# A change to a kernel

A Trainium2 kernel in raw Bass. Each change is traced through the code before it is run; then its result is given, and at the end why.

## The inputs

From the reference program:

~~~python
D_MODEL = 1024
BATCH = 1
SEQ = 256
DEPTH = 2
GRID_W = 64
CTX_LEN = 256
HEAD_DIM = 64
A_HEADS = 4
A_VDIM = 2 * HEAD_DIM
A_WIDTH = A_HEADS * A_VDIM
B_HEADS = 8
B_KV_HEADS = 2
B_REP = B_HEADS // B_KV_HEADS
B_WIDTH = B_HEADS * HEAD_DIM
A_Q_COLS = A_HEADS * 2 * HEAD_DIM
A_K_COLS = A_HEADS * 2 * HEAD_DIM
A_V_COLS = A_WIDTH
B_Q_COLS = B_HEADS * HEAD_DIM
B_K_COLS = B_KV_HEADS * HEAD_DIM
B_V_COLS = B_KV_HEADS * HEAD_DIM
IN_COLS = A_Q_COLS + A_K_COLS + A_V_COLS + B_Q_COLS + B_K_COLS + B_V_COLS
IN_SPLITS = (A_Q_COLS,
             A_Q_COLS + A_K_COLS,
             A_Q_COLS + A_K_COLS + A_V_COLS,
             A_Q_COLS + A_K_COLS + A_V_COLS + B_Q_COLS,
             A_Q_COLS + A_K_COLS + A_V_COLS + B_Q_COLS + B_K_COLS)
MIX_WIDTH = A_WIDTH + B_WIDTH
CONV_WIDTH = 3
MLP_HIDDEN = 4 * D_MODEL
ROPE_THETA = 10000.0
ROPE_FREQS = HEAD_DIM // 4
Q_BLOCK = 128
N_EVEN = (DEPTH + 1) // 2
N_ODD = DEPTH // 2
N_MOD = 6
EPS = 1e-6
DEPTH_2 = 1
def setup_inputs(seed=0):
    out = dict(first_inputs(seed))
    for name, value in second_inputs(seed + 1).items():
        if name != "x":
            out[name + "_2"] = value
    return out
def setup_inputs(seed=0):
    import zlib
    import numpy as np
    out = dict(_drawn_inputs(seed))
    spreads = {}
    factors = {'diff_lambda': 8.0,
     'diff_subln_g': 8.0,
     'q_norm_g': 8.0,
     'k_norm_g': 8.0,
     'conv_b': 8.0,
     'moba_q_gain_2': 5.832,
     'moba_k_gain_2': 4.59,
     'ffn_norm_g_2': 8.0,
     'peer_w_q_2': 3.982,
     'peer_sub_keys_2': 3.956,
     'peer_u_2': 4.364,
     'peer_v_2': 3.966}
    for name, (base, spread) in spreads.items():
        noise = np.random.default_rng([zlib.crc32(name.encode()), seed]).standard_normal(out[name].shape)
        drawn = base * np.exp(spread * noise) if base else spread * noise
        out[name] = __import__('jax').numpy.asarray(drawn.astype(out[name].dtype))
    for name, factor in factors.items():
        out[name] = (out[name] * factor).astype(out[name].dtype)
    return out
~~~

## The kernel

This version passes the check below. Parts that the changes do not touch are left out, as marked.

~~~python
from contextlib import ExitStack, contextmanager
import numpy as np
import concourse.bass as bass
from concourse import mybir
F32 = mybir.dt.float32
F32R = mybir.dt.float32r
U32 = mybir.dt.uint32
ALU = mybir.AluOpType
ACT = mybir.ActivationFunctionType
AX_X = mybir.AxisListType.X
P = 128
T = 256
D = 1024
KC = D // P
RING = 4
TRIP = 8
UNIT = 1024
ALPHA = 4.0 ** 0.25
LAM_INIT = 0.2
EPS = 1e-6
# ... lines 21 to 23 left out
TOPK = 16
# ... lines 25 to 29 left out
HOT_BANKS = 3
# ... lines 31 to 50 stand in the diff
FIRST_UNIT = {}
N_UNITS = 0
# ... lines 53 to 62 stand in the diff
SPLIT_IN_SLOT = [sum(IS_SPLIT[v] for v in range(_u % RING, _u + 1, RING)) for _u in range(N_UNITS)]
PARAM = {}
N_PARAM = 0
for _name, _n in (("c", 16), ("ada_b0", 48), ("ada_b1", 48), ("ln_g", 32), ("ln_b", 32), ("mix_g", 8),
                  ("ffn_g", 8), ("conv_w", 24), ("conv_b", 8), ("subln_g", 1), ("qn_g", 1), ("kn_g", 1),
                  ("mq_g", 1), ("mk_g", 1)):
    PARAM[_name] = N_PARAM
# ... lines 70 to 84 stand in the diff
FIRST_ORDER = (0, 4, 1, 5, 2, 6, 3, 7)
# ... lines 86 to 93 stand in the diff
    return 4 * min(GROUPS, -(-4 * (k + 1) // 5))
EARLY_BANKS = (4, 5, 0, 1)
A_MAPS = 2 * 4
MAPS = A_MAPS + 2 * 8
HEADS_AT = 15
# ... lines 99 to 102 left out
    def add(self, k=1):
        self.n += k
        return self.now()
    def now(self):
        return self.n if self.i is None else self.i * self.per + self.n
@contextmanager
def rolled(eng, trips, counts):
    was = {c: c.n for c, _ in counts}
    with eng.Fori(0, trips) as i:
# ... lines 112 to 114 left out
        for c, per in counts:
# ... lines 116 to 123 stand in the diff
            t = ctx.enter_context(nc.sbuf_tensor(name, shape, dt))
            at[name] = nc.sbuf_base - 4 * int(np.prod(shape[1:]))
            return t
        def rounded(name, like, shape, skip=0):
            return nc.alloc_sbuf_tensor_at(name, shape, F32R, offset=at[like] + 4 * skip)
        def sem(name):
            return ctx.enter_context(nc.semaphore(name))
# ... lines 131 to 133 left out
        late = sb("late", [P, 4096])
        resid = sb("resid", [P, 2, D])
        h = sb("h", [P, KC, T])
        par = sb("par", [P, N_PARAM])
# ... lines 138 to 144 stand in the diff
        ring_lo = rounded("ring_lo", "ring", [P, RING, UNIT])
# ... lines 146 to 153 left out
        def param(name, k=0, n=1):
            a = PARAM[name] + k
            return par[:, a:a + n]
        def const(name, n=P):
            return cst[:, CONST[name]:CONST[name] + n]
        def area(at, *shape):
            size = int(np.prod(shape))
            a = arena[:, at:at + size]
            if len(shape) == 2:
                a = a.rearrange("p (a b) -> p a b", b=shape[1])
            if len(shape) == 3:
                a = a.rearrange("p (a b c) -> p a b c", b=shape[1], c=shape[2])
            return a
        g_rows = [area(19456, 2, D), area(25600, 2, D)]
# ... lines 168 to 170 left out
        sq = area(23552, KC, T)
# ... lines 172 to 177 left out
        vare = area(29696, 2, 512)
# ... lines 179 to 213 left out
        QUARTER = 3 * N_EXP * T // 4
# ... lines 215 to 221 stand in the diff
        lamb = late[:, 3464:3720].rearrange("p (a n) -> p a n", a=4)
# ... lines 223 to 244 left out
        ps = ctx.enter_context(nc.psum_tensor("ps", [P, 8, 512], F32))
# ... lines 246 to 257 left out
        units_begun = sem("units_begun")
        full = [sem(f"full{b}") for b in range(8)]
        emptied = [sem(f"emptied{b}") for b in range(8)]
        params_in = sem("params_in")
# ... lines 262 to 269 stand in the diff
        h_act = sem("h_act")
        gate_rows_in = [sem(f"gate_rows_in{l}") for l in range(2)]
# ... lines 272 to 284 left out
        squared = sem("squared")
        var_ready = sem("var_ready")
        std_ready = sem("std_ready")
        centred = sem("centred")
        qk_ready = sem("qk_ready")
# ... lines 290 to 301 left out
        row_ready = sem("row_ready")
# ... lines 303 to 317 left out
        def unit_hi(act, u, i=None):
            s = u % RING
            act.wait_ge(landed[s], at_trip(i, 16 * TRIP // RING, 16 * (u // RING + 1)))
            act.activation(ring_hi[:, s, :], ring[:, s, :], ACT.Copy).then_inc(hi_ready, 1)
        def unit_lo(eng, u, i=None):
            s = u % RING
            eng.wait_ge(hi_ready, at_trip(i, TRIP, SPLIT_NO[u]))
            eng.tensor_tensor(ring_lo[:, s, :], ring[:, s, :], ring_hi[:, s, :],
                              ALU.subtract).then_inc(lo_ready[s], 1)
        block = ctx.enter_context(nc.Block())
        @block.tensor
        def _(pe):
            fills = [Count() for _ in range(8)]
            n_squared = Count()
            def start_fill(b):
                if fills[b].i is not None:
                    assert fills[b].n > 0
                if fills[b].n:
                    pe.wait_ge(emptied[b], fills[b].now())
# ... lines 337 to 340 left out
            def split_unit(u, i=None):
                pe.wait_ge(hi_ready, at_trip(i, TRIP, SPLIT_NO[u]))
                return ring_hi[:, u % RING, :], ring_lo[:, u % RING, :]
            def wait_unit_lo(u, i=None):
                pe.wait_ge(lo_ready[u % RING], at_trip(i, TRIP // RING, SPLIT_IN_SLOT[u]))
# ... lines 346 to 488 left out
            for g in range(EARLY_ADA // 4):
# ... lines 490 to 492 left out
                else:
# ... lines 494 to 537 stand in the diff
                one(6, const("rot_2d"), rope_s[t % 2].rearrange("p a b -> p (a b)")[:, 0:n], ps[:, 6, 0:n])
            def head_squares(t):
                pe.wait_ge(squared, n_squared.add())
# ... lines 541 to 561 left out
            def projections():
                for n, (t, half) in enumerate(PROJ_TILES):
# ... lines 564 to 567 left out
                    k_tile(PROJ_UNIT[n], lambda kc: hcat[:, kc, T if pair else 0:2 * T], 4 + t % 2, at=T * half,
                           done=tile_done(n) is not None)
                    if tile_done(n) is not None:
                        if t >= 1:
                            rotate(t - 1)
                        if 1 <= t <= 3:
# ... lines 574 to 581 stand in the diff
                    n = 13 + k4
                    w = unit(PROJ_UNIT[n])
                    for k2 in range(2):
                        kc = 2 * k4 + k2
                        for tt in range(4):
                            m = pe.matmul(ps[:, tt, :], hcat[:, kc, tt * P:(tt + 1) * P], w[:, k2 * 512:(k2 + 1) * 512],
                                          start=kc == 0, stop=kc == KC - 1)
                            if k2 == 0 and tt == 0:
                                m.then_inc(units_begun, 1)
                            elif kc == KC - 1:
# ... lines 592 to 599 stand in the diff
                start_fill(6)
                for tt in range(4):
                    for kc in range(KC):
                        m = pe.matmul(ps[:, 6, tt * P:(tt + 1) * P], hcat[:, kc, tt * P:(tt + 1) * P],
                                      w[:, kc * P:(kc + 1) * P], start=kc == 0, stop=kc == KC - 1)
                        if tt == 0 and kc == 0:
# ... lines 606 to 613 stand in the diff
                for k4 in range(4):
                    w_hi, w_lo = split_unit(u + k4)
# ... lines 616 to 632 left out
            def attention(n_maps, scores, keys_of, at_t, values, early=None, late_part=None):
                for m in range(n_maps + 2):
# ... lines 635 to 651 left out
                    if late_part is not None:
# ... lines 653 to 661 stand in the diff
# ... lines 662 to 678 left out
            def values_b(hd):
# ... lines 680 to 686 left out
# ... lines 687 to 692 stand in the diff
# ... lines 693 to 699 left out
            for m in range(MAPS + 3):
                if m < A_MAPS:
# ... lines 702 to 711 stand in the diff
                    pe.wait_ge(emptied[5], fills[5].now())
# ... lines 713 to 716 left out
                if 2 <= m < MAPS + 2:
# ... lines 718 to 720 left out
                    for kt in range(4):
                        t = pe.transpose(ps[:, b, kt * P:(kt + 1) * P], attn[:, m % 2, kt * P:(kt + 1) * P],
# ... lines 723 to 729 stand in the diff
# ... lines 730 to 732 left out
            def out_rows(stage, x_hi, x_lo, order, ready_at):
# ... lines 734 to 737 left out
# ... lines 738 to 745 stand in the diff
            out_rows("attn_out", mix_hi, mix_lo, MIX_ORDER, lambda kc: MIX_TILES_AT[kc])
            n_hid = Count()
            def mlp(l):
                u0 = FIRST_UNIT[f"mlp{l}"]
# ... lines 750 to 752 left out
                def down_up(j, i=None):
                    wait_hi, wait_lo = hid_waits()
                    rows_unit(u0 + 4 + 2 * j, hid_hi[:, j % 4, :], hid_lo[:, j % 4, :], wait_hi, wait_lo, i, first=j == 0)
# ... lines 756 to 777 left out
            h_tiles("conv_in", 8, h_hi_1)
            with rolled(pe, 2, [(fills[4], 4), (fills[5], 4)]) as i:
                for n in range(8, 16):
                    h_tile(FIRST_UNIT["conv_in"] + n, h_hi_1, 4 + n % 2, i)
# ... lines 782 to 950 left out
        def _(act):
            drains = {4: Count(), 5: Count()}
            steps = Count()
            act.dma_start(par[:, :], params).then_inc(params_in, 16)
            for dst, src in ((relb[0:32, :], rel_bias), (oneh[0:32, :], onehot), (dmask[0:8, :], dist_mask),
                             (lamb, lam_in), (cst[:, :], consts), (h[:, :, :], x_t), (z, ctx_t)):
                act.dma_start(dst, src).then_inc(inputs, 16)
# ... lines 958 to 965 stand in the diff
                act.wait_ge(full[b], drains[b].add())
                act.activation(dst, ps[:, b, 0:n], func, **kw).then_inc(emptied[b], 1)
            for g in range(EARLY_ADA // 4):
                act.wait_ge(full[EARLY_BANKS[g]], 1)
                act.activation(early_row[0:2, g, :], ps[0:2, EARLY_BANKS[g], :], ACT.Copy).then_inc(
# ... lines 971 to 974 left out
            def roots(n, k=1):
                for _ in range(k):
                    act.wait_ge(var_ready, n_var.add())
                    s = (n_var.n - 1) % 2
                    act.activation(vare[:, s, 0:n], vare[:, s, 0:n], ACT.Sqrt).then_inc(std_ready, 1)
            act.wait_ge(mod_cols, 1)
            for c, src in enumerate((h, z)):
                for kc in range(4, KC):
                    m = act.activation(hcat[:, kc, (1 - c) * T:(2 - c) * T], src[:, kc, :], ACT.Identity,
                                       scale=sc1p[:, kc, c:c + 1], bias=mod[0][:, SH1 + kc, c:c + 1])
# ... lines 985 to 1000 stand in the diff
                    drains[b].add()
                    if t <= 2:
                        act.wait_ge(full[b], drains[b].now())
                        act.activation(sq[:, 2 * t:2 * t + 2, :].rearrange("p a b -> p (a b)"), ps[:, b, :],
# ... lines 1005 to 1015 stand in the diff
# ... lines 1016 to 1030 left out
            def exp_b(m):
                c = m % 4
                act.activation(ps[:, c, :], ps[:, c, :], ACT.Exp, bias=nmax[:, c:c + 1], scale=SCALE,
                               accum_out=sums[:, c:c + 1]).then_inc(exp_ready, 1)
            def evac_ab(k, b):
                hd, qt = divmod(k, 2)
                act.activation(attn_t[:, hd % 2, :, qt * P:(qt + 1) * P],
                               ps[:, b, :].rearrange("p (a b) -> p a b", a=4), ACT.Copy).then_inc(emptied[b], 1)
            for m in range(MAPS + 2):
                if m < MAPS:
                    act.wait_ge(nmax_ready, n_nmax.add())
                    if m < A_MAPS:
# ... lines 1043 to 1054 stand in the diff
                    act.dma_start(bias, toeplitz).then_inc(bias_in, 16)
                    act.dma_start(resid[:, :, :], x_rows.rearrange("t p d -> p t d")).then_inc(x_rows_in, 16)
# ... lines 1057 to 1071 stand in the diff
            def deviation(tt):
# ... lines 1073 to 1142 left out
            def mlp(l):
                u0 = FIRST_UNIT[f"mlp{l}"]
                def hidden(j):
                    b = 4 + j % 2
                    act.wait_ge(full[b], drains[b].add())
                    act.activation(hid[:, j % 4, :], ps[:, b, 0:T], ACT.Relu).then_inc(emptied[b], 1)
# ... lines 1149 to 1154 stand in the diff
                with rolled(act, 7, [(drains[4], 2), (drains[5], 2)]) as i:
# ... lines 1156 to 1279 left out
        def _(dve):
            steps = Count()
            reads = {b: Count() for b in (0, 1, 2, 3, 6, 7)}
            def step(ins):
                ins.then_inc(dve_step, 1)
                steps.add()
            def settle():
                dve.wait_ge(dve_step, steps.now())
            def filled(b):
                dve.wait_ge(full[b], reads[b].add())
# ... lines 1290 to 1300 left out
            dve.wait_ge(act_step, 1)
# ... lines 1302 to 1309 stand in the diff
                                  par[:, bass.ds(PARAM[f"ada_b{l}"] + at, 4)].unsqueeze(2).broadcast_to([P, 4, 2]),
                                  ALU.add).then_inc(emptied[bank], 1)
            for g in range(EARLY_ADA // 4):
# ... lines 1313 to 1342 stand in the diff
            for c, src in enumerate((h, z)):
# ... lines 1344 to 1350 left out
            dve.tensor_tensor(rowbuf[0:8, :], rowbuf[0:8, :], dmask[0:8, :], ALU.add).then_inc(row_ready, 1)
            dve.wait_ge(row_ready, 1)
# ... lines 1353 to 1362 left out
            def variance(b, n=512):
                k = n_rstd.add()
                filled(b)
                dve.tensor_scalar(vare[:, (k - 1) % 2, 0:n], ps[:, b, 0:n], EPS, None, ALU.add).then_inc(var_ready, 1)
                dve.wait_ge(var_ready, k)
                dve.sem_inc(emptied[b], 1)
                return k
# ... lines 1370 to 1423 left out
            def scale_heads(t):
# ... lines 1425 to 1427 left out
# ... lines 1428 to 1433 stand in the diff
# ... lines 1434 to 1441 left out
                if n == 7:
                    inverse_root(heads, 24)
                    dve.sem_inc(rstd_ready, 1)
# ... lines 1445 to 1450 left out
# ... lines 1451 to 1462 stand in the diff
            dve.sem_inc(qk_ready, 1)
# ... lines 1464 to 1526 left out
            def norm_o(f):
# ... lines 1528 to 1533 left out
                dve.sem_inc(emptied[6], 1)
            for m in range(MAPS + 3):
                if m < A_MAPS:
# ... lines 1537 to 1545 stand in the diff
                if 1 <= m <= A_MAPS:
# ... lines 1547 to 1554 stand in the diff
# ... lines 1555 to 1557 left out
# ... lines 1558 to 1568 stand in the diff
# ... lines 1569 to 1686 left out
            def split_hidden(u0):
                def hidden(j):
                    dve.wait_ge(hid_ready, n_hid.add())
                    dve.tensor_copy(hid_hi[:, j % 4, :], hid2[:, j % 4, :]).then_inc(hid_hi_ready, 1)
                    dve.wait_ge(hid_hi_ready, n_hid.now())
                    dve.tensor_tensor(hid_lo[:, j % 4, :], hid2[:, j % 4, :], hid_hi[:, j % 4, :],
                                      ALU.subtract).then_inc(hid_lo_ready, 1)
# ... lines 1694 to 1699 stand in the diff
                        unit_lo(dve, u0 + 2 * j, i)
                hidden(31)
                unit_lo(dve, u0 + 62)
# ... lines 1703 to 1711 stand in the diff
# ... lines 1712 to 1716 left out
            for kc in range(KC):
# ... lines 1718 to 1740 left out
# ... lines 1741 to 1747 stand in the diff
# ... lines 1748 to 1883 left out
            step(dve.tensor_copy(iota16_ps, const("iota16", TOPK)))
# ... lines 1885 to 1949 left out
            dve.tensor_copy(iota_ps, const("iota")).then_inc(iota_ready, 1)
# ... lines 1951 to 2007 left out
        def _(pool):
            def units_lo(stage, trips, which=range(TRIP)):
                with pool.Fori(0, trips) as i:
# ... lines 2011 to 2019 stand in the diff
# ... lines 2020 to 2088 left out
        def _(sp):
# ... lines 2090 to 2093 left out
            with sp.Fori(1, N_UNITS // RING) as r:
                for s in range(RING):
                    sp.wait_ge(units_begun, r * RING + (s + 2 - RING))
                    load(r * RING + s, s)
            for v in range(N_UNITS // RING * RING, N_UNITS):
                sp.wait_ge(units_begun, v + 2 - RING)
# ... lines 2100 to 2103 left out
def _constants():
    c = np.zeros((P, N_CONST), np.float32)
# ... lines 2106 to 2112 stand in the diff
    def rotation(half):
        r = np.zeros((HEAD, HEAD))
        first = f % (2 * half) < half
        r[f[first], f[first] + half] = -1.0
        r[f[~first], f[~first] - half] = 1.0
# ... lines 2118 to 2124 stand in the diff
    t = np.arange(T)
# ... lines 2126 to 2129 left out
    put("cos_2d", np.tile(np.cos(ang), (2, 1)))
    put("sin_2d", np.tile(np.sin(ang), (2, 1)))
    half = HEAD // 2
    inv = np.float32(10000.0) ** (-np.arange(half, dtype=np.float32) / half)
    ang = (t[None].astype(np.float32) * inv[f % half][:, None]).astype(np.float32)
    put("cos_1d", np.tile(np.cos(ang), (2, 1)))
    put("sin_1d", np.tile(np.sin(ang), (2, 1)))
# ... lines 2137 to 2149 left out
    onehot = (np.arange(32)[:, None] == bucket[None]).astype(np.float32)
    mask = np.where(dist < 0, np.float32(MASKED), np.float32(0.0))
    return onehot, np.tile(mask, (8, 1)).astype(np.float32)
def _units(a):
    def tiles(w):
        return w.reshape(KC, P, -1, P).transpose(2, 1, 0, 3).reshape(-1, P, UNIT)
    def wide(w):
        return w.reshape(4, 2, P, -1, 512).transpose(3, 0, 2, 1, 4).reshape(-1, P, UNIT)
# ... lines 2158 to 2170 left out
    gate_b, gate_c, xv = np.split(a["conv_w_in"][0], 3, axis=1)
# ... lines 2172 to 2182 stand in the diff
        tiles(a["ret_w_branch_2"][0]),
        a["moba_w_branch_2"][0].reshape(4, P, 4, 2 * P).transpose(2, 1, 0, 3).reshape(-1, P, UNIT),
        rows(a["w_out_2"][0]), tiles(a["peer_w_q_2"][0]),
        keys.transpose(2, 0, 1).reshape(P, 2, UNIT).transpose(1, 0, 2),
# ... lines 2187 to 2192 stand in the diff
    twice = lambda v: np.tile(v.reshape(-1), 2).reshape(P, 1)
# ... lines 2194 to 2197 left out
    return np.ascontiguousarray(np.concatenate(parts, axis=1))
def kernel(**inputs):
# ... lines 2200 to 2203 left out
    stream = np.empty((N_UNITS, P, UNIT), np.float32)
    at = 0
# ... lines 2206 to 2211 left out
    onehot, dist_mask = _distances()
    arrays = {
        "stream": stream, "x_t": features(a["x"]), "x_rows": np.ascontiguousarray(a["x"].reshape(2, P, D)), "ctx_t": features(a["ctx"]), "params": _params(a),
# ... lines 2215 to 2228 stand in the diff
~~~

## The check

Each version is built for the chip and then run in the instruction-level simulator with its race detector on. The run must end, and the outputs must be finite and agree with the reference within bounds. A version can fail by a data race, a semaphore race, a deadlock, NaN or inf, wrong values, a read of memory that it has not written, or a refusal by the build. The simulator fills memory that was never written with NaN and refuses most reads of bytes that still belong to an earlier tile.

## Change 1, to the kernel above

~~~diff
--- before.py
+++ after.py
@@ -31,20 +31,22 @@
 GATED_UNITS = N_EXP - FIRST_GATED
 ADA_UNITS = 48
 EARLY_ADA = 16
-LATE_ADA = 2 * ADA_UNITS - EARLY_ADA
+ASIDE = 2 * ADA_UNITS - EARLY_ADA
 PROJ_TILES = [(0, 0), (0, 1), (1, 0), (1, 1), (2, 0), (3, 0), (3, 1), (4, 0), (4, 1), (5, 0), (6, 0), (7, 0), (8, 0)]
 N_PROJ = 18
-MID_ADA = 24
-def late_after(n):
-    return range(4 * n // 3, 4 * (n + 1) // 3)
+ASIDE_SLOTS = 4
+ASIDE_PER_PROJ = [1, 1, 1, 1, 3, 1, 1, 1, 1, 3, 3, 3, 3, 3, 3, 3, 3, 5]
+ASIDE_MAPS = 16
+ASIDE_AT_MAP = [*range(8), *range(9, 24, 2)]
+ASIDE_MLP = ASIDE - sum(ASIDE_PER_PROJ) - ASIDE_MAPS
+ASIDE_LEAD = 2
+def aside_after(n):
+    return range(sum(ASIDE_PER_PROJ[:n]), sum(ASIDE_PER_PROJ[:n + 1]))
 def tile_done(n):
     if n < len(PROJ_TILES) and (n + 1 == len(PROJ_TILES) or PROJ_TILES[n + 1][0] != PROJ_TILES[n][0]):
         return PROJ_TILES[n][0]
     return None
-FRONT = []
-for _n in range(N_PROJ):
-    FRONT += [(f"proj{_n}", 1), (f"ada_mid{_n}", len(late_after(_n)))]
-STAGES = [("ada0", EARLY_ADA), *FRONT, ("ada_late", LATE_ADA - MID_ADA), ("attn_out", 8), ("mlp0", 64),
+STAGES = [("ada0", EARLY_ADA), ("proj", N_PROJ), ("attn_out", 8), ("mlp0", 64),
           ("conv_in", 24), ("conv_out", 8), ("mlp1", 64), ("in2_qk", 16), ("in2_v", 12), ("in2_gates", 24),
           ("ret_out", 8), ("moba_out", 4), ("out2", 8), ("peer_q", 16), ("peer_keys", 2),
           ("peer_u", N_EXP), ("peer_v", N_EXP)]
@@ -53,10 +55,8 @@
 for _name, _n in STAGES:
     FIRST_UNIT[_name] = N_UNITS
     N_UNITS += _n
-LATE_UNIT = [FIRST_UNIT[f"ada_mid{_n}"] + _k for _n in range(N_PROJ) for _k in range(len(late_after(_n)))]
-LATE_UNIT += [FIRST_UNIT["ada_late"] + _k for _k in range(LATE_ADA - MID_ADA)]
-PROJ_UNIT = [FIRST_UNIT[f"proj{_n}"] for _n in range(N_PROJ)]
-SPLIT_STAGES = (*(f"ada_mid{_n}" for _n in range(N_PROJ)), "ada_late", "attn_out", "mlp0", "conv_in", "conv_out", "mlp1",
+PROJ_UNIT = [FIRST_UNIT["proj"] + _n for _n in range(N_PROJ)]
+SPLIT_STAGES = ("attn_out", "mlp0", "conv_in", "conv_out", "mlp1",
                 "in2_qk", "in2_v", "in2_gates", "out2", "peer_q", "peer_u", "peer_v")
 IS_SPLIT = [_name in SPLIT_STAGES for _name, _n in STAGES for _ in range(_n)]
 SPLIT_NO = np.cumsum(IS_SPLIT).tolist()
@@ -70,15 +70,16 @@
     N_PARAM += _n
 CONST = {}
 N_CONST = 0
-for _name, _n in (("ident", P), ("of_c", P), ("mean_64", P), ("mean_128", P), ("rot_2d", P), ("rot_1d", P),
-                  ("iota", P), ("iota16", TOPK), ("pair", 8), ("flip", P), ("cos_2d", T), ("sin_2d", T), ("cos_1d", T), ("sin_1d", T)):
+for _name, _n in (("ident", P), ("mean_64", P), ("mean_128", P), ("rot_2d", P), ("rot_1d", P),
+                  ("iota", P), ("iota16", TOPK), ("flip", P), ("cos_2d", T), ("sin_2d", T), ("cos_1d", T), ("sin_1d", T)):
     CONST[_name] = N_CONST
     N_CONST += _n
 DIST = 384
 DEC = 384
 SH1, SC1, G1, SH2, SC2, G2 = range(0, 48, 8)
-LATE_ROW_ORDER = [*range(12), 14, 15, 16, 17, 12, 13, 18, 19]
-LATE_ROWS = [divmod(EARLY_ADA + 4 * _r, ADA_UNITS) for _r in LATE_ROW_ORDER]
+ASIDE_ORDER = [(0, at + k) for at in (G1, SH2, SC2, G2) for k in range(8)]
+ASIDE_ORDER += [(1, at + k) for at in (SH1, SC1, G1, SH2, SC2, G2) for k in range(8)]
+GATE_AT = {7: (0, 0), 31: (0, 1)}
 MIX_ORDER = (4, 5, 0, 1, 6, 2, 3, 7)
 MIX_TILES_AT = {4: 1, 5: 2, 0: 3, 1: 3, 6: 4, 2: 5, 3: 5, 7: 6}
 TURN_ORDER = (0, 1, 4, 5, 2, 3, 6, 7)
@@ -86,8 +87,6 @@
 TURN_BANKS = (6, 7, 0, 1)
 ACT_TILES = 6
 GROUP = 4
-def is_gate_row(at):
-    return at // 8 * 8 in (G1, G2)
 def groups_before(k):
     return range(-(-4 * k // 5), min(GROUPS, -(-4 * (k + 1) // 5)))
 def tokens_gated(k):
@@ -116,8 +115,8 @@
             assert c.n - was[c] == per, (c.n, was[c], per)
     for c, per in counts:
         c.i, c.n = None, was[c] + per * trips
-def build(nc, stream, x_t, x_rows, ctx_t, params, consts, decay, lam_in, rel_bias, onehot, dist_mask, ada_rows, ln_rows,
-          bias_rows, out):
+def build(nc, stream, x_t, x_rows, ctx_t, params, consts, decay, lam_in, rel_bias, onehot, dist_mask, aside_w, c_row, ln_rows,
+          bias_rows, gate_cols, out):
     with ExitStack() as ctx:
         at = {}
         def sb(name, shape, dt=F32):
@@ -138,7 +137,6 @@
         cst = sb("cst", [P, N_CONST])
         mod = [sb(f"mod{l}", [P, 48, 2]) for l in range(2)]
         cact = sb("cact", [P, KC, 2])
-        cact4 = sb("cact4", [P, KC, 4], F32R)
         small = sb("small", [P, 160])
         gate_hi = sb("gate_hi", [P, T])
         gate_lo = sb("gate_lo", [P, T])
@@ -215,7 +213,8 @@
         sco = area(QUARTER, 2, 16, P)
         cand = area(QUARTER + 4096, 8, TOPK * TOPK)
         early_row = area(14336, EARLY_ADA // 4, 512)
-        mod_row = late[:, 2048:3072].rearrange("p (b n) -> p b n", b=2)
+        aside = [area(31744, UNIT), area(25600, UNIT), area(26624, UNIT), late[:, 2048:3072]]
+        c_all = area(28672, UNIT)
         bias = late[:, 0:2048].rearrange("p (h k) -> p h k", h=8)
         rowbuf = late[:, 3072:3072 + DIST]
         relb = late[:, 3456:3464]
@@ -262,8 +261,13 @@
         inputs = sem("inputs")
         bias_in = sem("bias_in")
         cact_ready = sem("cact_ready")
-        cact_hi = sem("cact_hi")
-        cact4_ready = sem("cact4_ready")
+        c_in = sem("c_in")
+        c_all_ready = sem("c_all_ready")
+        aside_in = [sem(f"aside_in{k}") for k in range(ASIDE_SLOTS)]
+        aside_product = sem("aside_product")
+        aside_done = sem("aside_done")
+        gate_column = sem("gate_column")
+        gate_out = [sem(f"gate_out{n}") for n in range(4)]
         sin_ready = sem("sin_ready")
         rstd_ready = sem("rstd_ready")
         h_dve = sem("h_dve")
@@ -494,44 +498,6 @@
                     early_columns(g - 1)
             early_columns(EARLY_ADA // 4 - 1)
             bias_row()
-            def ada_columns(row, with_heads=False):
-                pe.wait_ge(emptied[7], fills[7].now())
-                if is_gate_row(LATE_ROWS[row][1]):
-                    t = pe.matmul(ps[:, 7, :], const("of_c")[0:4, :], mod_row[0:4, 0, :], start=True, stop=True)
-                    t.then_inc(full[7], 1)
-                    fills[7].add()
-                    return
-                if with_heads:
-                    pe.wait_ge(squared, n_squared.add())
-                    for c in range(8):
-                        pe.matmul(ps[:, 7, 8 + c:9 + c], sq[:, c // 2, (c % 2) * P:(c % 2 + 1) * P],
-                                  const("mean_128", 1), start=True, stop=True)
-                for q in range(4):
-                    t = pe.matmul(ps[:, 7, 2 * q:2 * q + 2], mod_row[0:4, 0, q * P:(q + 1) * P],
-                                  const("pair", 2)[0:4, :], start=True, stop=True)
-                t.then_inc(full[7], 1)
-                fills[7].add()
-            def late_unit(k, columns=True):
-                if k % 4 == 0:
-                    if k and columns:
-                        ada_columns(k // 4 - 1)
-                    start_fill(7)
-                w_hi, w_lo = split_unit(LATE_UNIT[k])
-                for w in (w_hi, w_lo):
-                    if w is w_lo:
-                        wait_unit_lo(LATE_UNIT[k])
-                    for k2 in range(2):
-                        kc = 2 * (k % 4) + k2
-                        t = pe.matmul(ps[0:4, 7, :], cact4[:, kc, :], w[:, k2 * 512:(k2 + 1) * 512],
-                                      start=w is w_hi and kc == 0, stop=w is w_lo and kc == KC - 1)
-                        if w is w_hi and k2 == 0:
-                            t.then_inc(units_begun, 1)
-                if k % 4 == 3:
-                    t.then_inc(full[7], 1)
-                    fills[7].add()
-            def ada_pair(q, columns=False):
-                late_unit(MID_ADA + 2 * q, columns)
-                late_unit(MID_ADA + 2 * q + 1)
             def rotate(t):
                 n = 512 if t in (0, 1, 3, 4) else T
                 pe.wait_ge(sin_ready, t + 1)
@@ -574,8 +540,6 @@
                             head_squares(t - 1)
                         if 4 <= t <= 6:
                             spread_roots(t - 4)
-                    for k in late_after(n):
-                        late_unit(k)
                 for tt in range(4):
                     start_fill(tt)
                 for k4 in range(4):
@@ -592,8 +556,6 @@
                                 m.then_inc(full[tt], 1)
                     if k4 == 0:
                         rotate(8)
-                    for k in late_after(n):
-                        late_unit(k)
                 for tt in range(4):
                     fills[tt].add()
                 w = unit(PROJ_UNIT[17])
@@ -606,8 +568,6 @@
                             m.then_inc(units_begun, 1)
                 m.then_inc(full[6], 1)
                 fills[6].add()
-                for k in late_after(17):
-                    late_unit(k)
             def h_v_units(u, h_hi):
                 for tt in range(2):
                     start_fill(tt)
@@ -653,9 +613,7 @@
                         late_part(m)
             pe.wait_ge(h_dve, 1)
             pe.wait_ge(h_act, 1)
-            pe.wait_ge(cact4_ready, 1)
             projections()
-            ada_pair(0, True)
             pe.wait_ge(qk_ready, n_qk.add())
             def scores_a(m):
                 hd, qt = divmod(m, 2)
@@ -687,6 +645,14 @@
                 if g == 1:
                     m.then_inc(full[b], 1)
                     fills[b].add()
+            def head_o_squares():
+                pe.wait_ge(squared, n_squared.add())
+                start_fill(7)
+                for c in range(8):
+                    m = pe.matmul(ps[:, 7, c:c + 1], sq[:, c // 2, (c % 2) * P:(c % 2 + 1) * P], const("mean_128", 1),
+                                  start=True, stop=True)
+                m.then_inc(full[7], 1)
+                fills[7].add()
             def spread_o_roots(f):
                 if f == 0:
                     pe.wait_ge(rstd_ready, 2)
@@ -702,10 +668,8 @@
                     scores_a(m)
                 elif m < MAPS:
                     scores_b(m - A_MAPS)
-                k = MID_ADA + 2 * (m + 1)
-                if k % 4 == 0:
-                    ada_columns(k // 4 - 1, m == HEADS_AT)
-                late_unit(k, False)
+                if m == HEADS_AT:
+                    head_o_squares()
                 if m >= 4 and m % 2 == 0:
                     hd = m // 2 - 2
                     pe.wait_ge(emptied[4], fills[4].now())
@@ -723,7 +687,6 @@
                                          const("ident"))
                     t.then_inc(full[b], 1)
                     fills[b].add()
-                late_unit(k + 1, False)
                 if m in SPREAD_AT:
                     spread_o_roots(SPREAD_AT.index(m))
             def out_tiles(stage, src, mark_name):
@@ -738,8 +701,6 @@
                 for n in range(KC - GROUP):
                     kc = order[n]
                     rows_unit(FIRST_UNIT[stage] + n, x_hi[:, kc, :], x_lo[:, kc, :], ready(kc), lambda: None, first=n == 0)
-                    if stage == "attn_out" and n == 0:
-                        ada_columns(LATE_ADA // 4 - 1)
                 last = order[KC - GROUP:]
                 rows_group(FIRST_UNIT[stage] + KC - GROUP, [x_hi[:, kc, :] for kc in last], [x_lo[:, kc, :] for kc in last],
                            [ready(kc) for kc in last], [lambda: None] * GROUP)
@@ -958,8 +919,9 @@
             act.wait_ge(params_in, 16)
             act.activation(cact[:, :, :], param("c", 0, 16).rearrange("p (k c) -> p k c", c=2),
                            ACT.Silu).then_inc(cact_ready, 1)
-            act.wait_ge(cact_ready, 1)
-            act.activation(cact4[:, :, 0:2], cact[:, :, :], ACT.Copy).then_inc(cact_hi, 1)
+            act.dma_start(c_all, bass.AP(c_row.tensor, c_row.offset, [[0, P], [1, D]])).then_inc(c_in, 16)
+            act.wait_ge(c_in, 16)
+            act.activation(c_all, c_all, ACT.Silu).then_inc(c_all_ready, 1)
             act.wait_ge(lam_sum, 1)
             act.activation(lam2, lam2, ACT.Exp).then_inc(act_step, 1)
             def drain(b, dst, func=ACT.Copy, n=T, **kw):
@@ -985,16 +947,29 @@
                 m.then_inc(h_act, 1)
             def on_all(rows, k):
                 return bass.AP(rows.tensor, rows.offset + k * D, [[0, P], [1, D]])
-            def gate_rows(l):
-                for k in range(2):
-                    act.dma_start(g_rows[l][:, k, :], on_all(ada_rows, 2 * l + k)).then_inc(gate_rows_in[l], 16)
+            def aside_load(k):
+                s = k % ASIDE_SLOTS
+                if k >= ASIDE_SLOTS:
+                    act.wait_ge(aside_done, k - ASIDE_SLOTS + 1)
+                act.dma_start(aside[s], aside_w[k]).then_inc(aside_in[s], 16)
+            def gate_column_out(l, k):
+                n = 2 * l + k
+                act.wait_ge(gate_column, n + 1)
+                at = G2 if k else G1
+                act.dma_start(bass.AP(gate_cols.tensor, gate_cols.offset + n * D, [[1, P], [P, KC]]),
+                              mod[l][:, at:at + KC, 0], allow_slow_non_contiguous=True).then_inc(gate_out[n], 16)
+            def gate_row_in(l, k):
+                n = 2 * l + k
+                act.wait_ge(gate_out[n], 16)
+                act.dma_start(g_rows[l][:, k, :], on_all(gate_cols, n)).then_inc(gate_rows_in[l], 16)
             def norm_rows(r):
                 for k in range(2):
                     act.dma_start(ln_at[r % 2][:, k, :], on_all(ln_rows, 2 * r + k)).then_inc(ln_rows_in[r], 16)
-            gate_rows(0)
+            for k in range(ASIDE_SLOTS - 1):
+                aside_load(k)
+            act.wait_ge(row_ready, 1)
+            aside_load(ASIDE_SLOTS - 1)
             for n in range(N_PROJ):
-                for k in late_after(n):
-                    unit_hi(act, LATE_UNIT[k])
                 t = tile_done(n)
                 if t is not None:
                     b = 4 + t % 2
@@ -1005,11 +980,14 @@
                                        ACT.Square).then_inc(squared, 1)
                 if t == 3:
                     roots(24)
-                    act.wait_ge(row_ready, 1)
                     act.dma_start(bias_rows, rowbuf[0:8, :]).then_inc(row_out, 16)
-            gate_rows(1)
-            for k in range(MID_ADA, MID_ADA + 4):
-                unit_hi(act, LATE_UNIT[k])
+                for k in aside_after(n):
+                    aside_load(k + ASIDE_SLOTS)
+                if n == 7:
+                    gate_column_out(0, 0)
+                if n == 9:
+                    gate_row_in(0, 0)
+            gate_column_out(0, 1)
             n_nmax = Count()
             def attention(n_maps, exp_of, evac_of, between=None):
                 for m in range(n_maps + 1):
@@ -1043,12 +1021,22 @@
                         exp_a(m)
                     else:
                         exp_b(m - A_MAPS)
-                k = MID_ADA + 2 * (m + 2)
-                unit_hi(act, LATE_UNIT[k])
+                if m == 2:
+                    gate_row_in(0, 1)
                 if m >= 2:
                     act.wait_ge(full[4 + m % 2], drains[4 + m % 2].add())
                     evac_ab(m - 2, 4 + m % 2)
-                unit_hi(act, LATE_UNIT[k + 1])
+                if m in ASIDE_AT_MAP:
+                    q = ASIDE_AT_MAP.index(m)
+                    k = sum(ASIDE_PER_PROJ) + q
+                    act.wait_ge(aside_product, q + 1)
+                    l, at_col = ASIDE_ORDER[k]
+                    act.activation(aside[k % ASIDE_SLOTS], aside[k % ASIDE_SLOTS], ACT.Copy,
+                                   accum_out=mod[l][:, at_col, 0:1]).then_inc(aside_done, 1)
+                    if q + ASIDE_SLOTS < ASIDE_MAPS:
+                        aside_load(k + ASIDE_SLOTS)
+                if m >= MAPS:
+                    unit_hi(act, FIRST_UNIT["attn_out"] + m - MAPS)
                 if m == A_MAPS:
                     act.wait_ge(row_out, 16)
                     toeplitz = bass.AP(bias_rows.tensor, bias_rows.offset, [[1, P], [DIST, 8], [1, T]])
@@ -1057,15 +1045,12 @@
                     act.wait_ge(h_dve, 2)
                     act.wait_ge(h_act, 2)
                     norm_rows(0)
-                if m == MAPS:
-                    act.wait_ge(qk_ready, 1)
-                    norm_rows(1)
                 if m == HEADS_AT - 2:
                     act.wait_ge(o_ready, 1)
                     act.activation(sq[:, 0:4, :], o_a, ACT.Square).then_inc(squared, 1)
                 if m == HEADS_AT:
                     roots(8)
-            for n in range(KC):
+            for n in range(2, KC):
                 unit_hi(act, FIRST_UNIT["attn_out"] + n)
             n_centred = Count()
             n_norm, n_stat, n_scale, n_square = Count(), Count(), Count(), Count()
@@ -1149,6 +1134,25 @@
                     act.wait_ge(emptied[b], drains[b].now())
                     act.activation(hid2[:, j % 4, :], hid[:, j % 4, :], ACT.Square).then_inc(hid_ready, 1)
                 unit_hi(act, u0 + 2)
+                if l == 0:
+                    first = ASIDE - ASIDE_MLP
+                    for j in range(31):
+                        hidden(j)
+                        for n in ((3 + j,) if j < 3 else (2 * j, 2 * j + 1)):
+                            unit_hi(act, u0 + n)
+                        if j < ASIDE_MLP:
+                            aside_load(first + j)
+                        if j == ASIDE_MLP + ASIDE_LEAD + 1:
+                            for k in range(2):
+                                gate_column_out(1, k)
+                            norm_rows(1)
+                        if j == ASIDE_MLP + ASIDE_LEAD + 3:
+                            for k in range(2):
+                                gate_row_in(1, k)
+                    hidden(31)
+                    unit_hi(act, u0 + 62)
+                    unit_hi(act, u0 + 63)
+                    return
                 for j in range(3):
                     hidden(j)
                     unit_hi(act, u0 + 3 + j)
@@ -1302,8 +1306,6 @@
             step(dve.tensor_tensor(nlam, lam2[:, 1:2], lam2[:, 0:1], ALU.subtract))
             settle()
             step(dve.tensor_scalar(nlam, nlam, -LAM_INIT, None, ALU.add))
-            dve.wait_ge(cact_hi, 1)
-            dve.tensor_tensor(cact4[:, :, 2:4], cact[:, :, :], cact4[:, :, 0:2], ALU.subtract).then_inc(cact4_ready, 1)
             def mod_columns(l, bank, at):
                 filled(bank)
                 dve.tensor_tensor(mod[l][:, bass.ds(at, 4), :], ps[:, bank, 0:8].rearrange("p (a b) -> p a b", b=2),
@@ -1313,30 +1315,16 @@
                 mod_columns(0, 6 + g % 2, 4 * g)
             reads[0].add()
             reads[1].add()
-            def late_columns(row, with_heads=False):
-                l, at = LATE_ROWS[row]
-                if is_gate_row(at):
-                    if at % 8 == 0:
-                        dve.wait_ge(gate_rows_in[l], 32)
-                    half = at % 8 // 4
-                    dst = g_rows[l][:, int(at >= G2), half * 512:(half + 1) * 512]
-                    filled(7)
-                    dve.tensor_tensor(dst, ps[:, 7, :], dst, ALU.add).then_inc(emptied[7], 1)
-                    return
-                if not with_heads:
-                    mod_columns(l, 7, at)
-                    return
-                filled(7)
-                step(dve.tensor_tensor(mod[l][:, at:at + 4, :], ps[:, 7, 0:8].rearrange("p (a b) -> p a b", b=2),
-                                       param(f"ada_b{l}", at, 4).unsqueeze(2).broadcast_to([P, 4, 2]), ALU.add))
-                k = n_rstd.add()
-                dve.tensor_scalar(vare[:, (k - 1) % 2, 0:8], ps[:, 7, 8:16], EPS, None, ALU.add).then_inc(var_ready, 1)
-                settle()
-                dve.wait_ge(var_ready, k)
-                dve.sem_inc(emptied[7], 1)
-            def late_row():
-                filled(7)
-                dve.tensor_copy(mod_row[0:4, 0, :], ps[0:4, 7, :]).then_inc(emptied[7], 1)
+            def aside_column(k):
+                s = k % ASIDE_SLOTS
+                l, at_col = ASIDE_ORDER[k]
+                dve.wait_ge(aside_in[s], 16 * (k // ASIDE_SLOTS + 1))
+                dve.scalar_tensor_tensor(out=aside[s], in0=aside[s], scalar=1.0, in1=c_all, op0=ALU.mult, op1=ALU.mult,
+                                         accum_out=mod[l][:, at_col, 0:1]).then_inc(aside_done, 1)
+            def add_bias(l, at_col, n, done):
+                dve.wait_ge(aside_done, done)
+                m = mod[l][:, at_col:at_col + n, 0]
+                return dve.tensor_tensor(m, m, param(f"ada_b{l}", at_col, n), ALU.add)
             dve.wait_ge(emptied[7], reads[7].now())
             dve.tensor_scalar(sc1p, mod[0][:, SC1:SC1 + 8, :], 1.0, None, ALU.add).then_inc(mod_cols, 1)
             dve.wait_ge(mod_cols, 1)
@@ -1428,6 +1416,7 @@
                 dst = zk[:, 4, :].rearrange("p (a b) -> p a b", a=2) if t == 2 else roped(t)
                 dve.tensor_tensor(dst, ps[:, b, :].rearrange("p (a b) -> p a b", a=2), dst,
                                   ALU.mult).then_inc(emptied[b], 1)
+            dve.wait_ge(c_all_ready, 1)
             for n in range(N_PROJ):
                 t = tile_done(n)
                 if t is not None:
@@ -1451,12 +1440,10 @@
                 if n == 17:
                     filled(6)
                     dve.tensor_copy(bv.rearrange("p a b -> p (a b)"), ps[:, 6, :]).then_inc(emptied[6], 1)
-                for k in late_after(n):
-                    if k and k % 4 == 0:
-                        late_columns(k // 4 - 1)
-                    if k % 4 == 3:
-                        late_row()
-            late_columns(MID_ADA // 4 - 1)
+                for k in aside_after(n):
+                    aside_column(k)
+                    if k in GATE_AT:
+                        add_bias(0, G2 if GATE_AT[k][1] else G1, KC, k + 1).then_inc(gate_column, 1)
             for b in (0, 1, 3):
                 dve.wait_ge(emptied[b], reads[b].n)
             dve.wait_ge(emptied[6], reads[6].n)
@@ -1537,9 +1524,8 @@
                     max_a(m)
                 elif m < MAPS:
                     max_b(m - A_MAPS)
-                k = MID_ADA + 2 * (m + 1)
-                if k % 4 == 0:
-                    late_columns(k // 4 - 1, m == HEADS_AT)
+                if m == HEADS_AT:
+                    variance(7, 8)
                 if m == HEADS_AT + 2:
                     inverse_root(n_rstd.n, 8)
                     dve.sem_inc(rstd_ready, 1)
@@ -1547,8 +1533,6 @@
                     norm_a(m - 1)
                 elif A_MAPS < m <= MAPS:
                     norm_b(m - 1 - A_MAPS)
-                if k % 4 == 2 and k + 1 < LATE_ADA - 1:
-                    unit_lo(dve, LATE_UNIT[k + 1])
                 if m >= 4 and m % 2 == 0:
                     hd = m // 2 - 2
                     if hd < 4:
@@ -1558,11 +1542,8 @@
                     if hd == 3:
                         dve.wait_ge(emptied[6], reads[6].n)
                         dve.sem_inc(o_ready, 1)
-                if k % 4 == 2:
-                    late_row()
                 if m in SPREAD_AT:
                     norm_o(SPREAD_AT.index(m))
-            late_columns(LATE_ADA // 4 - 1)
             def wait_branch(name):
                 dve.wait_ge(emptied[4], mark[name][0])
                 dve.wait_ge(emptied[5], mark[name][1])
@@ -1694,6 +1675,21 @@
                 for j in range(3):
                     unit_lo(dve, u0 + 2 + j)
                     hidden(j)
+                    if u0 == FIRST_UNIT["mlp0"] and j >= ASIDE_LEAD:
+                        aside_column(ASIDE - ASIDE_MLP + j - ASIDE_LEAD)
+                if u0 == FIRST_UNIT["mlp0"]:
+                    for j in range(3, 31):
+                        hidden(j)
+                        unit_lo(dve, u0 + 2 * j)
+                        if j - ASIDE_LEAD < ASIDE_MLP:
+                            aside_column(ASIDE - ASIDE_MLP + j - ASIDE_LEAD)
+                        if j - ASIDE_LEAD == ASIDE_MLP:
+                            for at_col in (G1, G2):
+                                add_bias(1, at_col, KC, ASIDE).then_inc(gate_column, 1)
+                    hidden(31)
+                    unit_lo(dve, u0 + 62)
+                    unit_lo(dve, u0 + 63)
+                    return
                 with rolled(dve, 7, [(n_hid, 4)]) as i:
                     for j in range(3, 7):
                         hidden(j)
@@ -1703,9 +1699,14 @@
                 unit_lo(dve, u0 + 63)
             unit_lo(dve, FIRST_UNIT["attn_out"] + KC - 1)
             dve.wait_ge(x_rows_in, 16)
+            step(add_bias(0, SH2, 2 * KC, 24))
+            settle()
             fold(0, 0, SC2, SH2)
+            dve.wait_ge(gate_rows_in[0], 32)
             layer_norm(g_rows[0][:, 0, :])
             split_hidden(FIRST_UNIT["mlp0"])
+            step(add_bias(1, SH1, 2 * KC, 48))
+            settle()
             fold(1, 1, SC1, SH1)
             dve.wait_ge(resid_done, 1)
             layer_norm(g_rows[0][:, 1, :])
@@ -1741,7 +1742,10 @@
                 settle()
                 split_tile(y_ps, conv_hi[:, kc, :], conv_lo[:, kc, :])
             unit_lo(dve, FIRST_UNIT["conv_out"] + KC - 1)
+            step(add_bias(1, SH2, 2 * KC, 72))
+            settle()
             fold(2, 1, SC2, SH2)
+            dve.wait_ge(gate_rows_in[1], 32)
             dve.wait_ge(resid_done, 2)
             layer_norm(g_rows[1][:, 0, :])
             split_hidden(FIRST_UNIT["mlp1"])
@@ -2011,9 +2015,11 @@
                     for n in which:
                         unit_lo(pool, FIRST_UNIT[stage] + n, i)
             odd = range(1, TRIP, 2)
-            for k in range(LATE_ADA):
-                if k < MID_ADA or k % 4 != 3 or k == LATE_ADA - 1:
-                    unit_lo(pool, LATE_UNIT[k])
+            pool.wait_ge(c_all_ready, 1)
+            for k in range(sum(ASIDE_PER_PROJ), sum(ASIDE_PER_PROJ) + ASIDE_MAPS):
+                a = aside[k % ASIDE_SLOTS]
+                pool.wait_ge(aside_in[k % ASIDE_SLOTS], 16 * (k // ASIDE_SLOTS + 1))
+                pool.tensor_tensor(a, a, c_all, ALU.mult).then_inc(aside_product, 1)
             n_pool = Count()
             def residual(r):
                 after = mark["rows", r]
@@ -2106,7 +2112,6 @@
     def put(name, a):
         c[:, CONST[name]:CONST[name] + a.shape[1]] = a
     put("ident", np.eye(P))
-    put("of_c", np.concatenate([np.tile([[1.0], [0.0]], (2, P)), np.zeros((P - 4, P))]))
     put("mean_64", np.kron(np.eye(2), np.full((HEAD, HEAD), 1.0 / HEAD)))
     put("mean_128", np.full((P, P), 1.0 / P))
     f = np.arange(HEAD)
@@ -2118,7 +2123,6 @@
         return np.kron(np.eye(2), r).T
     put("rot_2d", rotation(HEAD // 4))
     put("rot_1d", rotation(HEAD // 2))
-    put("pair", np.concatenate([np.tile(np.eye(2), (2, 1)), np.zeros((P - 4, 2))]))
     put("flip", np.eye(P)[::-1])
     put("iota", np.tile(np.arange(P), (P, 1)))
     put("iota16", np.tile(np.arange(TOPK), (P, 1)))
@@ -2172,11 +2176,8 @@
     keys = a["peer_sub_keys_2"][0].reshape(16, N_EXP, P)
     u = a["peer_u_2"][0].reshape(N_EXP, N_EXP, KC, P)
     proj = np.concatenate([tiles(bq), tiles(bk), tiles(aq), tiles(ak), wide(v), tiles(bvw)])
-    ada = np.concatenate([wide(a["ada_w"][0]), wide(a["ada_w"][1])])
-    late = ada[EARLY_ADA:].reshape(-1, 4, P, UNIT)[LATE_ROW_ORDER].reshape(-1, P, UNIT)
-    front = [part for n in range(N_PROJ) for part in (proj[n:n + 1], late[late_after(n).start:late_after(n).stop])]
     return [
-        ada[:EARLY_ADA], *front, late[MID_ADA:],
+        wide(a["ada_w"][0])[:EARLY_ADA], proj,
         rows(np.concatenate([wo[:512], wo_b]))[list(MIX_ORDER)], *mlp(a["mlp_w1"][0], a["mlp_w2"][0]),
         np.stack([tiles(gate_c), tiles(xv), tiles(gate_b)], axis=1).reshape(-1, P, UNIT), rows(a["conv_w_out"][0]), *mlp(a["mlp_w1"][1], a["mlp_w2"][1]),
         tiles(rq), tiles(rk), tiles(mq), tiles(mk), wide(rvw), wide(mvw), tiles(rg), tiles(ga), tiles(gb),
@@ -2187,6 +2188,9 @@
         u.transpose(1, 3, 2, 0).reshape(N_EXP, P, UNIT),
         a["peer_v_2"][0].reshape(N_EXP, N_EXP, UNIT).transpose(1, 0, 2),
     ]
+def _aside(a):
+    columns = [w.T.reshape(ADA_UNITS, P, D) for w in a["ada_w"]]
+    return np.ascontiguousarray(np.stack([columns[l][at] for l, at in ASIDE_ORDER]))
 def _params(a):
     def cols(v):
         return np.ascontiguousarray(v).reshape(-1, P).T
@@ -2215,14 +2219,15 @@
         "consts": _constants(), "decay": _decay(),
         "lam_in": np.ascontiguousarray(np.broadcast_to(a["diff_lambda"], (P, 4, HEAD))),
         "rel_bias": np.ascontiguousarray(a["rel_bias_2"]), "onehot": onehot, "dist_mask": dist_mask,
-        "ada_rows": np.ascontiguousarray(a["ada_b"].reshape(2, 6, D)[:, [2, 5]].reshape(4, D)),
+        "aside_w": _aside(a), "c_row": np.ascontiguousarray(a["c"][0].reshape(D)),
         "ln_rows": np.ascontiguousarray(np.stack([a["ln_g"].reshape(4, D), a["ln_b"].reshape(4, D)], axis=1).reshape(8, D)),
     }
     nc = bacc.Bacc("TRN2", target_bir_lowering=False, num_devices=1)
     args = [nc.dram_tensor(n, v.shape, F32, kind="ExternalInput").ap() for n, v in arrays.items()]
     bias_rows = nc.dram_tensor("bias_rows", (8, DIST), F32).ap()
+    gate_cols = nc.dram_tensor("gate_cols", (4, D), F32).ap()
     out = nc.dram_tensor("out", (2, P, D), F32, kind="ExternalOutput").ap()
-    build(nc, *args, bias_rows, out)
+    build(nc, *args, bias_rows, gate_cols, out)
     r = run_bass_kernel_spmd(nc, [arrays], core_ids=[0])
     y = r.results[0]["out"]
     return np.ascontiguousarray(y).reshape(1, T, D)
~~~

### Trace

1. The hunks, in order.
- Constants: `LATE_ADA` becomes `ASIDE` = 96−16 = 80. The late ada stages leave the unit stream and `proj` becomes one stage of 18. `of_c` and `pair` go. `ASIDE_ORDER` and `GATE_AT` come in.
- Buffers: `cact4` and `mod_row` go. `aside` has four slots (arena 31744, 25600, 26624 and `late[2048:3072]`), and `c_all` is arena 28672.
- Semaphores: `c_in`, `c_all_ready`, `aside_in[4]`, `aside_product`, `aside_done`, `gate_column` and `gate_out[4]` are new.
- PE: late units on bank 7 go, and `head_o_squares` keeps one bank 7 fill.
- ACT: loads, gate round trip through DRAM `gate_cols`, accumulating copies, mlp0 unrolled, `norm_rows(1)` moved.
- DVE: `aside_column`, `add_bias`, `variance(7, 8)`, mlp0 unrolled, new `gate_rows_in` waits.
- Pool: 16 products replace the late `unit_lo`.
- Host: `_aside`, `c_row`.

2. Counts. `ASIDE_PER_PROJ` has 18 entries: 1+1+1+1+3+1+1+1+1 = 11, eight threes make 35, and the 5 makes 40. `ASIDE_AT_MAP` has 8+8 = 16 entries. `ASIDE_MLP` = 80−40−16 = 24. `ASIDE_ORDER` has 32+48 = 80 entries. These agree.

3. Do rolled loops keep their slots? `attn_out` began at unit 16+18+80 = 114 and now begins at 34; both are 2 modulo 4 and modulo 8. `SPLIT_NO` and `SPLIT_IN_SLOT` are computed from `STAGES`, and the units leaving before it number 80, a multiple of 8. Closed.

4. Slots during projections. ACT preloads 0 to 2, waits `row_ready`, and loads 3. At n it runs `aside_load(k + ASIDE_SLOTS)`, so loads 4 to 43. Load 4 waits `aside_done` ≥ 1, load 8 waits 5, load 43 waits 40. DVE waits `aside_in[s]` at 16·(k//4+1), so k=0 needs 16, k=5 needs 32 on slot 1, k=39 needs 160 on slot 3. One transfer per slot is in flight, as the Trainium skill's DMA page asks where a semaphore counts completions. Closed.

5. Can ACT waiting for DVE at the same n make a cycle? ACT waits for and squares only the tiles t ≤ 2, before its loads. PE rotates t−1 after tile t, whose bank was drained at t−2. At n=6 ACT runs `roots(24)` before loading; DVE reaches `inverse_root(heads, 24)` at n=7. Before the loop, `c_all_ready` comes early from ACT, and `row_ready` follows DVE's half of `h`, which waits for `mod_cols`. DVE's tile body is partly left out; the printed lines show no DVE wait on a later ACT trip.

6. Is `aside_done` met by mixed increments? DVE gives 1 to 40. ACT gives 41 to 56 only after its own wait for 40 with load 43. DVE's k=56 needs load 56, which ACT issues after its map loop. The sources are chained: DVE, ACT, DVE, the last link by DVE's wait for `hid_ready` in `hidden(2)`, ahead of k=56. `add_bias` waits 8, 32, 24, 48, 72 and 80 each fall after the last column that they need (G1 0–7, SH2/SC2 8–23, G2 24–31, layer 1 SH1/SC1 32–47, SH2/SC2 56–71). Closed.

7. Maps. Pool k=40 needs `aside_in[0]` ≥ 176, given by load 40. It multiplies in place and raises `aside_product` to 1; ACT at m=0 waits 1, copies with `accum_out`, and loads 44 after `aside_done` ≥ 41. At q=11 it loads 55; q=12 to 15 load nothing. The last, q=15 at m=23, waits 16. Pool touches SBUF only, so its operands are legal as to memory space.

8. mlp0. ACT at j=0 loads 56 (waits 53, met). At j=4 load 60 waits 57, which is DVE's k=56 at its j=2; that trip needs `hidden(2)` and unit u0+4, both issued by ACT at j≤2. At j=23 load 79 waits 76, DVE's k=75 at j=21. DVE at j=25 does k=79, and at j=26 raises `gate_column` to 3 and 4 after waiting for 80. ACT at j=27 waits 3 and 4; DVE at j=26 needs only ACT's trip 26. ACT at j=29 waits `gate_out`. Unit order is 3,4,5, then 2j and 2j+1 to 61, then 62, 63. Drains advance 14 per bank over j=3..30, as seven rolled trips of two did. Closed.

9. Does the gate trip keep its order? k=7 falls at n=5 and ACT sends at n=7; k=31 falls at n=15 and ACT sends after the loop. The store writes element p+128·kc at n·D, and `on_all(gate_cols, n)` reads D elements after `gate_out[n]` ≥ 16. Both rows add 16 to `gate_rows_in[l]`, and DVE waits 32 before `layer_norm(g_rows[0][:, 0, :])` and before `g_rows[1]`. Closed by those two waits.

10. Do slots 1 and 2 collide with `g_rows[1]`? It is 25600..27648, exactly slots 1 and 2. Its fill waits on `gate_out`, after `gate_column` 4, after `aside_done` 80. Closed. `norm_rows(1)` follows the same wait, so an overlap of its rows with `c_all` would be safe too. `vare` begins at 29696, where `c_all` ends; `sq` ends at 25600. Slot 0 ends at 32768. Other arena and `late` residents during projections and mlp0 are left out.

11. Bank 7. PE at m=15 waits `squared`, then `start_fill(7)`, then eight columns, `full[7]` and `fills[7].add()`. DVE at m=15 does `variance(7, 8)`, one `reads[7]` and one `emptied[7]`. ACT's `roots(8)` at m=15 takes the `var_ready`. The eight matmuls are each single and use disjoint columns; the Trainium skill's PSUM page says `first_mm` clears bits, not data. Closed.

12. Operands. `scalar_tensor_tensor` takes two SBUF inputs, both from partition 0, so the Vector page's quadrant hazard does not arise. `_aside` puts w[:, at·128+p] on partition p, and the product with Silu(c) summed over 1024 is the column. `c_all` is loaded, waited for (`c_in` 16) and activated before `c_all_ready`.

13. Only column 0 of late `mod` is now written. The body of `fold` is left out; the ctx column serves SH1 and SC1 of layer 0, which the early path still fills through `mod_columns`. Whether early columns name `pair` is also in left-out lines.

14. `unit_hi` for `attn_out` 0 and 1 moves to m=24 and 25, and `range(2, KC)` follows, so each is issued once in order. Unit 34's load waits `units_begun` ≥ 32, met in projections. Closed.

15. No fault follows from the printed lines. The riskiest access is the DMA into `g_rows[1]` over slots 1 and 2, closed by `add_bias(1, at_col, KC, ASIDE).then_inc(gate_column, 1)`. What remains is unseen arena residents and `fold`. The forecast is a pass.

Verdict before the run: it passes the check (chance of passing: 72 in 100).

### Result

The version passed the check. It also gave the right result on a Trainium2 chip.

## Why change 1 passed

A near version failed with a semaphore race:

~~~text
SemaphoreRace: Activation (I-9427) waits for semaphore $139 gate_out >= 48, which can be met by Activation (I-9405) (incremented it to 48) and also by Activation (I-9407) (incremented it to 64): on hardware the wait may pass after either.
~~~

From that version to this one:

~~~diff
--- before.py
+++ after.py
@@ -268,5 +268,5 @@
         aside_done = sem("aside_done")
         gate_column = sem("gate_column")
-        gate_out = sem("gate_out")
+        gate_out = [sem(f"gate_out{n}") for n in range(4)]
         sin_ready = sem("sin_ready")
         rstd_ready = sem("rstd_ready")
@@ -958,8 +958,8 @@
                 at = G2 if k else G1
                 act.dma_start(bass.AP(gate_cols.tensor, gate_cols.offset + n * D, [[1, P], [P, KC]]),
-                              mod[l][:, at:at + KC, 0], allow_slow_non_contiguous=True).then_inc(gate_out, 16)
+                              mod[l][:, at:at + KC, 0], allow_slow_non_contiguous=True).then_inc(gate_out[n], 16)
             def gate_row_in(l, k):
                 n = 2 * l + k
-                act.wait_ge(gate_out, 16 * (n + 1))
+                act.wait_ge(gate_out[n], 16)
                 act.dma_start(g_rows[l][:, k, :], on_all(gate_cols, n)).then_inc(gate_rows_in[l], 16)
             def norm_rows(r):
~~~

The place most easily broken is the trip of the gate columns through DRAM `gate_cols`. ACT makes four stores, each of eight columns of `mod`, with `gate_column_out` and reads each back with `gate_row_in`, and the read may start only when its own store has landed.

The near version counted all four stores on one `gate_out` and waited `16 * (n + 1)`. For layer 1, ACT issues `gate_column_out(1, 0)` and `gate_column_out(1, 1)` back to back, with no wait for the first store's completion before the second. The message shows a wait for 48 met by the increment to 48 and also by the one to 64; these are the third and fourth stores, both of layer 1, and the wait with n=2 in `gate_row_in(1, 0)`.

The Trainium skill's DMA page gives the rule: a DMA's 16 increments come from engines that finish independently, so two DMAs in flight on one semaphore can fill each other's count, and each in-flight slot needs its own semaphore. A threshold of 48 therefore does not prove that store n=2 has landed.

Here `gate_out = [sem(f"gate_out{n}") for n in range(4)]` gives each store its own semaphore, and `act.wait_ge(gate_out[n], 16)` can be met only by that store. Each semaphore is used once per run of the code, so 16 is its full count. `gate_column` orders the DVE writes of `mod` before the stores.

The trace in hindsight. The forecast was right. Step 9 reaches the deciding wait: it pairs each `gate_cols` read with `gate_out[n]` ≥ 16, though it does not say why the two stores of layer 1 need separate semaphores. Step 4 applies the one-transfer-per-semaphore rule to the `aside_in` slots, and step 6 orders the mixed `aside_done` increments; both hold on recount.

Step 5 rested partly on left-out DVE lines, step 10 on unseen arena and `late` residents, and step 13 on the unseen body of `fold` and the early columns. The pass settles these doubts for the simulated run, and the chip run gave the right result.

To carry over. When a kernel adds several DMA stores whose data is read back, check whether two can be in flight on one semaphore; if so, a cumulative threshold below their total does not name the store that landed, and a semaphore each, a wait between them, or one wait for the total before any read cures it.
